# Staging of the final-norm epilogue across the next token block's output projection, with a simpler feed-forward tail for the third block

A Trainium2 kernel in Tile, reviewed for correctness before it was run.

## The reference

~~~python
import math
import jax, jax.numpy as jnp
from jax import lax
import numpy as np
D_MODEL = 1024
BATCH = 1
SEQ = 2048
DEPTH = 1
CHUNK = 64
MIX_WIDTH = D_MODEL
CONV_A_WIDTH = D_MODEL // 4
CONV_A_K = 3
CONV_B_WIDTH = D_MODEL // 4
CONV_B_K = 31
SB_HEAD_DIM = 64
SB_HEADS = (MIX_WIDTH - CONV_A_WIDTH - CONV_B_WIDTH) // SB_HEAD_DIM
SB_WIDTH = SB_HEADS * SB_HEAD_DIM
SB_BLOCK = 128
D_FF = 4 * D_MODEL
IN_COLS = 3 * CONV_A_WIDTH + 2 * CONV_B_WIDTH + 3 * SB_WIDTH
RMS_EPS = 1e-6
LN_EPS = 1e-5
kernel_name = "hymba_style_conv_stickbreaking_hybrid"
def _rmsnorm(x, g):
    xf = x.astype(jnp.float32)
    y = xf * lax.rsqrt(jnp.mean(xf * xf, axis=-1, keepdims=True) + RMS_EPS)
    return (y * g.astype(jnp.float32)).astype(x.dtype)
def _layernorm(x, g, b):
    xf = x.astype(jnp.float32)
    mu = jnp.mean(xf, axis=-1, keepdims=True)
    var = jnp.mean(jnp.square(xf - mu), axis=-1, keepdims=True)
    y = (xf - mu) * lax.rsqrt(var + LN_EPS)
    return (y * g.astype(jnp.float32) + b.astype(jnp.float32)).astype(x.dtype)
def _causal_dwconv(x, w):
    k, c = w.shape
    return lax.conv_general_dilated(
        x, w[:, None, :].astype(x.dtype),
        window_strides=(1,), padding=((k - 1, 0),),
        dimension_numbers=("NWC", "WIO", "NWC"),
        feature_group_count=c)
def _stick_breaking(q, k, v):
    t_len = q.shape[2]
    scale = 1.0 / math.sqrt(q.shape[-1])
    outs = []
    for q0 in range(0, t_len, SB_BLOCK):
        kv_len = q0 + SB_BLOCK
        qb = q[:, :, q0:kv_len]
        kb = k[:, :, :kv_len]
        vb = v[:, :, :kv_len]
        z = jnp.einsum("bhqd,bhkd->bhqk", qb, kb).astype(jnp.float32) * scale
        t_idx = q0 + jnp.arange(SB_BLOCK)[:, None]
        s_idx = jnp.arange(kv_len)[None, :]
        mask = s_idx < t_idx
        log_beta = jax.nn.log_sigmoid(z)
        log_1m = jnp.where(mask, log_beta - z, 0.0)
        suffix = lax.cumsum(log_1m, axis=3, reverse=True) - log_1m
        a = jnp.where(mask, jnp.exp(log_beta + suffix), 0.0)
        outs.append(jnp.einsum("bhqk,bhkd->bhqd", a.astype(v.dtype), vb))
    return jnp.concatenate(outs, axis=2)
def _layer(x, g_attn, w_in, w_conv_a, w_conv_b, b_conv_b, ln_b_g, ln_b_b, w_out,
           g_ffn, w_ff1, w_ff2):
    bsz, t_len, _ = x.shape
    h = _rmsnorm(x, g_attn)
    p = h @ w_in
    o0 = 0
    def take(n):
        nonlocal o0
        s = p[..., o0:o0 + n]
        o0 += n
        return s
    a_b = take(CONV_A_WIDTH)
    a_c = take(CONV_A_WIDTH)
    a_h = take(CONV_A_WIDTH)
    b_glu = take(2 * CONV_B_WIDTH)
    q = take(SB_WIDTH)
    k = take(SB_WIDTH)
    v = take(SB_WIDTH)
    y_a = a_b * _causal_dwconv(a_c * a_h, w_conv_a)
    g = b_glu[..., :CONV_B_WIDTH] * jax.nn.sigmoid(b_glu[..., CONV_B_WIDTH:])
    g = _causal_dwconv(g, w_conv_b) + b_conv_b
    y_b = jax.nn.silu(_layernorm(g, ln_b_g, ln_b_b))
    def heads(t):
        return t.reshape(bsz, t_len, SB_HEADS, SB_HEAD_DIM).transpose(0, 2, 1, 3)
    o = _stick_breaking(heads(q), heads(k), heads(v))
    y_c = o.transpose(0, 2, 1, 3).reshape(bsz, t_len, SB_WIDTH)
    x = x + jnp.concatenate([y_a, y_b, y_c], axis=-1) @ w_out
    h2 = _rmsnorm(x, g_ffn)
    x = x + jnp.square(jax.nn.relu(h2 @ w_ff1)) @ w_ff2
    return x
def setup_inputs(seed: int = 0) -> dict:
    key = jax.random.key(seed)
    ks = jax.random.split(key, 14)
    f32 = jnp.float32
    def nrm(k, shape, scale):
        return jax.random.normal(k, shape, f32) * scale
    return {
        "x": nrm(ks[0], (BATCH, SEQ, D_MODEL), 1.0),
        "g_attn": 1.0 + nrm(ks[1], (DEPTH, D_MODEL), 0.02),
        "w_in": nrm(ks[2], (DEPTH, D_MODEL, IN_COLS), D_MODEL ** -0.5),
        "w_conv_a": nrm(ks[3], (DEPTH, CONV_A_K, CONV_A_WIDTH), CONV_A_K ** -0.5),
        "w_conv_b": nrm(ks[4], (DEPTH, CONV_B_K, CONV_B_WIDTH), CONV_B_K ** -0.5),
        "b_conv_b": nrm(ks[5], (DEPTH, CONV_B_WIDTH), 0.02),
        "ln_b_g": 1.0 + nrm(ks[6], (DEPTH, CONV_B_WIDTH), 0.02),
        "ln_b_b": nrm(ks[7], (DEPTH, CONV_B_WIDTH), 0.02),
        "w_out": nrm(ks[8], (DEPTH, MIX_WIDTH, D_MODEL), MIX_WIDTH ** -0.5),
        "g_ffn": 1.0 + nrm(ks[9], (DEPTH, D_MODEL), 0.02),
        "w_ff1": nrm(ks[10], (DEPTH, D_MODEL, D_FF), D_MODEL ** -0.5),
        "w_ff2": nrm(ks[11], (DEPTH, D_FF, D_MODEL), D_FF ** -0.5),
        "g_final": 1.0 + nrm(ks[12], (D_MODEL,), 0.02),
    }
def reference(x, g_attn, w_in, w_conv_a, w_conv_b, b_conv_b, ln_b_g, ln_b_b, w_out,
              g_ffn, w_ff1, w_ff2, g_final):
    for l in range(DEPTH):
        x = _layer(x, g_attn[l], w_in[l], w_conv_a[l], w_conv_b[l], b_conv_b[l],
                   ln_b_g[l], ln_b_b[l], w_out[l], g_ffn[l], w_ff1[l], w_ff2[l])
    return _rmsnorm(x, g_final)
_drawn_inputs = setup_inputs
def setup_inputs(seed=0):
    import zlib
    import numpy as np
    out = dict(_drawn_inputs(seed))
    spreads = {}
    factors = {'g_attn': 2.87,
     'b_conv_b': 16.888,
     'ln_b_g': 64.0,
     'ln_b_b': 64.0,
     'g_ffn': 10.94,
     'g_final': 8.27}
    for name, (base, spread) in spreads.items():
        noise = np.random.default_rng([zlib.crc32(name.encode()), seed]).standard_normal(out[name].shape)
        drawn = base * np.exp(spread * noise) if base else spread * noise
        out[name] = __import__('jax').numpy.asarray(drawn.astype(out[name].dtype))
    for name, factor in factors.items():
        out[name] = (out[name] * factor).astype(out[name].dtype)
    return out
~~~

## The kernel before

This version passed the check below.

Parts that the change does not touch are left out, as marked.

~~~python
from contextlib import ExitStack
import concourse.bass as bass
import concourse.tile as tile
from concourse import mybir
from concourse.masks import make_identity
F32 = mybir.dt.float32
F32R = mybir.dt.float32r
I32 = mybir.dt.int32
AF = mybir.ActivationFunctionType
ALU = mybir.AluOpType
PSUM = bass.MemoryType.PSUM
DRAM = bass.MemoryType.DRAM
P = 128
S = 2048
D = 1024
DC = D // P
TB = 512
H = 8
HD = 64
FF = 4096
FC = FF // P
G = 4
HP = 200
LEFT = (0, 0, 0, 1, 0, 0, 0, 1)
RMS_EPS = 1e-6
LN_EPS = 1e-5
UNITS = ["G0", "G1", "A0", "A1", "A2", "K0", "K1", "Q0", "Q1", "V0", "V1"]
def f(ap):
    return ap.bitcast(F32)
class Side:
    def __init__(self, gen):
        self.gen, self.done, self.live = gen, 0.0, True
    def advance(self, upto):
        while self.live and self.done < upto:
            try:
                c = next(self.gen)
            except StopIteration:
                self.live = False
                return
            if c is None:
                return
            self.done += c
def weave(main, sides):
    done = 0.0
    sides = [(s, s.done, cost, t0, t1, last) for s, cost, t0, t1, last in sides]
# ... lines 46 to 51 left out
class Trunk:
# ... lines 53 to 67 left out
    def mm3(self, ps, items, start=True, stop=True):
        n = len(items)
        for k, (wh, wl, xh, xl) in enumerate(items):
            self.nc.tensor.matmul(ps, wh, xh, start=start and k == 0, stop=False)
        for wh, wl, xh, xl in items:
            self.nc.tensor.matmul(ps, wl, xh, start=False, stop=False)
        for k, (wh, wl, xh, xl) in enumerate(items):
            self.nc.tensor.matmul(ps, wh, xl, start=False, stop=stop and k == n - 1)
    def rsqrt(self, ss, scale, eps, cols=slice(0, 4)):
        nc, pool = self.nc, self.tiny
        y = pool.tile([P, 4], F32, name="rs_y", tag="rs_y", bufs=6)
        v = pool.tile([P, 4], F32, name="rs_v", tag="rs_v")[:, cols]
        hv = pool.tile([P, 4], F32, name="rs_h", tag="rs_h")[:, cols]
        t = pool.tile([P, 4], F32, name="rs_t", tag="rs_t")[:, cols]
# ... lines 82 to 85 left out
        else:
            nc.vector.scalar_tensor_tensor(v, ss[:, cols], scale, eps[:, cols], op0=ALU.mult, op1=ALU.add)
        nc.vector.tensor_scalar(hv, v, -0.5, None, op0=ALU.mult)
        nc.vector.tensor_scalar(yi, v.bitcast(I32), 1, None, op0=ALU.logical_shift_right)
        nc.vector.tensor_scalar(yi, yi, -1, 0x5F3759DF, op0=ALU.mult, op1=ALU.add)
        for _ in range(3):
# ... lines 92 to 107 left out
    def psum(self, name, tag):
        return self.ps.tile([P, TB], F32, name=name, tag=tag, bufs={"d": 4, "z": 2, "q": 1, "o": 1}[tag])
    def small(self, name, bufs=2):
        return self.tiny.tile([P, 4], F32, name=name, tag=name, bufs=bufs)
    def consts(self, ctx):
        nc, tc, a = self.nc, self.tc, self.a
        c = self.c = ctx.enter_context(tc.tile_pool(name="consts", bufs=1))
        self.tiny = ctx.enter_context(tc.tile_pool(name="tiny", bufs=2))
        self.ps = ctx.enter_context(tc.tile_pool(name="ps", bufs=1, space=PSUM))
        self.dr = ctx.enter_context(tc.tile_pool(name="dr", bufs=1, space=DRAM))
        self.gvec = {}
        t = c.tile([P, DC], F32, name="g_attn")
        nc.scalar.dma_start(t, a["g_attn"].rearrange("(d p) -> p d", p=P))
        self.gvec["g_attn"] = t
        self.gt = c.tile([P, 2, 30], F32, name="gt")
        self.ut = c.tile([P, 2, 2], F32, name="ut")
        nc.vector.memset(self.gt, 0.0)
        nc.vector.memset(self.ut, 0.0)
        self.ident = c.tile([P, P], F32, name="ident")
        make_identity(nc, self.ident)
        self.ones2 = c.tile([P, 2], F32, name="ones2")
        nc.vector.memset(self.ones2, 1.0)
        self.avg = c.tile([P, P], F32, name="avg")
        nc.vector.memset(self.avg, 1.0 / 256.0)
        self.KQ = self.dr.tile([H // 2, 2, P, 3, S], F32, name="KQ")
        self.VS = self.dr.tile([H, S, 2 * HD], F32, name="VS")
        self.Y = self.dr.tile([D, S], F32, name="Y")
        self.split_w = {n: self.dr.tile([k, 2, P, 2, DC // 2, P], F32, name="s_" + n) for n, k in (("w_out", DC), ("w1", FC))}
        self.split_w["w2"] = self.dr.tile([FC // G, DC // 2, P, 2, G, 2, P], F32, name="s_w2")
    def vectors(self):
        nc, tc, a, c = self.nc, self.tc, self.a, self.c
        for name in ("g_ffn", "g_final"):
            t = c.tile([P, DC], F32, name=name)
            self.dma(t, a[name].rearrange("(d p) -> p d", p=P))
            self.gvec[name] = t
        self.wa = c.tile([P, 2, 3], F32, name="wa")
        self.dma(self.wa, a["w_conv_a"].rearrange("(c p) k -> p c k", p=P))
        self.wb = c.tile([P, 2, 31], F32, name="wb")
        self.dma(self.wb, a["w_conv_b"].rearrange("(c p) k -> p c k", p=P))
        self.vb = {}
        for name in ("b_conv_b", "ln_b_g", "ln_b_b"):
            t = c.tile([P, 2], F32, name=name)
            self.dma(t, a[name].rearrange("(c p) -> p c", p=P))
            self.vb[name] = t
    def attention_consts(self, ctx):
        nc = self.nc
        c = ctx.enter_context(self.tc.tile_pool(name="aconsts", bufs=1))
        self.d1 = c.tile([P, 16, 33], F32, name="d1")
        nc.vector.memset(self.d1, 0.0)
        nc.vector.memset(self.d1[:, :, 32:33], 1.0)
    def p_pools(self, ctx):
        tc = self.tc
        self.wp = ctx.enter_context(tc.tile_pool(name="wp", bufs=1))
        self.xp = ctx.enter_context(tc.tile_pool(name="xp", bufs=1))
        self.st = ctx.enter_context(tc.tile_pool(name="st1", bufs=1))
        self.raw1 = ctx.enter_context(tc.tile_pool(name="raw1", bufs=1))
        self.mx = ctx.enter_context(tc.tile_pool(name="mx", bufs=1))
    def make_h(self, hf, tb, eng):
        nc = self.nc
        g = 2 * hf + tb
        ss = self.mx.tile([P, TB], F32, name="ss", tag="ss", bufs=2)
        for d in range(DC):
            t = self.rp.tile([P, TB], F32, name="xraw", tag="raw", bufs=self.rb)
            self.dma(t, self.a["xT"][d * P : (d + 1) * P, g * TB : (g + 1) * TB])
            gv = self.gvec["g_attn"][:, d : d + 1]
            hi = self.xp.tile([P, TB], F32R, name=f"xh{tb}_{d}", tag=f"xh{tb}", bufs=DC)
            lo = self.xp.tile([P, TB], F32R, name=f"xl{tb}_{d}", tag=f"xl{tb}", bufs=DC)
# ... lines 175 to 184 left out
    def norm_x(self, g):
        with self.tc.high_priority(offset=HP):
            self.norm_x_(g)
    def norm_x_(self, g):
# ... lines 189 to 191 left out
        R = self.mx.tile([P, TB], F32, name="R", tag="Rs", bufs=3)
        nc.scalar.activation(R, self.spread(y, tag), AF.Copy)
        self.R[g], self.rv[g] = R, y
    def w_load(self, n):
        for _ in self.w_steps(n):
            pass
    def w_steps(self, n):
        u = n % len(UNITS)
        lo = self.wp.tile([P, DC, 256], F32R, name=f"wl{n}", tag="wl", bufs=2)
        hi = self.wp.tile([P, DC, 256], F32R, name=f"wh{n}", tag="wh", bufs=2)
        for q in range(4):
            qs = slice(2 * q, 2 * q + 2)
            t = self.rp.tile([P, TB], F32, name="wraw", tag="raw", bufs=self.rb).rearrange("p (d c) -> p d c", d=2)
# ... lines 205 to 212 left out
    def p_start(self):
        nc = self.nc
        ws = [self.w_steps(0), self.w_steps(1)]
        for tb, units in ((0, (0, 1)), (1, (0,))):
            xs = self.make_h(0, tb, nc.vector)
            tiles = {(u, s): self.psum("ps_p", "dz"[tb]) for u in units for s in range(2)}
            for d in range(DC):
                next(xs)
                if tb == 0 and d % 2 == 0:
                    for w in ws:
                        next(w)
                for (u, sub), ps in tiles.items():
                    wh, wl, xh, xl = self.p_items(u, sub, tb, d)
                    nc.tensor.matmul(ps, wh, xh, start=d == 0, stop=False)
                    nc.tensor.matmul(ps, wl, xh, start=False, stop=False)
                    nc.tensor.matmul(ps, wh, xl, start=False, stop=d == DC - 1)
            for it in [xs] + ws:
                for _ in it:
                    pass
            if tb == 0:
                self.vectors()
# ... lines 234 to 236 left out
    def p_evac(self, hf, u, sub, tb, ps):
# ... lines 238 to 241 left out
        R = self.R[gtb]
        sig, ca = self.sig, self.ca
        if kind[0] == "G":
            c = u
            if sub == 0:
                t = mx.tile([P, TB], F32, name="sig", tag="sig", bufs=2)
# ... lines 248 to 251 left out
            else:
                g = mx.tile([P, 30 + TB], F32, name=f"g{c}_{gtb}", tag="g", bufs=4)
# ... lines 254 to 257 left out
        elif kind[0] == "A":
            c, role = divmod(2 * (u - 2) + sub, 3)
            if role == 0:
                t = mx.tile([P, TB], F32, name="ac", tag="sig", bufs=2)
# ... lines 262 to 264 left out
            elif role == 1:
                ub = mx.tile([P, 2 + TB], F32, name=f"u{c}_{gtb}", tag="u", bufs=2)
# ... lines 267 to 269 left out
                t = mx.tile([P, TB], F32, name="ca", tag="ca", bufs=2)
                nc.vector.tensor_scalar(t, ub[:, 0:TB], self.wa[:, c, 0:1], None, op0=ALU.mult)
                for k in (1, 2):
                    nc.vector.scalar_tensor_tensor(t, ub[:, k : k + TB], self.wa[:, c, k : k + 1], t, op0=ALU.mult, op1=ALU.add)
                nc.gpsimd.tensor_tensor(t, t, R, op=ALU.mult)
                ca[c, tb] = t
            else:
                y = self.st.tile([P, TB], F32, name="ya", tag="y", bufs=2)
                nc.vector.tensor_tensor(y, ps, ca[c, tb], op=ALU.mult)
                self.dma(self.Y[c * P : (c + 1) * P, ts], y)
        else:
            t = self.st.tile([P, TB], F32, name="kq", tag="y", bufs=2)
            nc.vector.tensor_tensor(t, ps, R, op=ALU.mult)
            hi = self.st.tile([P, TB], F32R, name="khi", tag="hi", bufs=self.sb)
            lo = self.st.tile([P, TB], F32R, name="klo", tag="lo", bufs=self.sb)
# ... lines 285 to 294 left out
    def p_v(self, hf, u, tb):
# ... lines 296 to 298 left out
        for b in range(4):
            ps = self.psum("ps_v", "d")[:, :256]
            bs = slice(b * P, (b + 1) * P)
            for d in range(DC):
                xh, xl = self.xh[tb][d][:, bs], self.xl[tb][d][:, bs]
                nc.tensor.matmul(ps, xh, hi[:, d, :], start=d == 0, stop=False)
                nc.tensor.matmul(ps, xh, lo[:, d, :], start=False, stop=False)
                nc.tensor.matmul(ps, xl, hi[:, d, :], start=False, stop=d == DC - 1)
            vt = self.st.tile([P, TB], F32R, name="vt", tag="hi", bufs=self.sb).rearrange("p (h a c) -> p h a c", h=4, a=2)
            pv = ps.rearrange("p (h c) -> p h c", h=4)
# ... lines 309 to 318 left out
    def p_half(self, hf):
# ... lines 320 to 324 left out
        for u, tb in order:
            n = hf * nu + u
            if (tb == 0 or (hf, u) == (0, 1)) and n + 1 < 2 * nu and n + 1 not in self.w:
                self.w_load(n + 1)
            if UNITS[u][0] == "V":
                yield from self.p_v(hf, u, tb)
            else:
                for sub in range(2):
                    ps = self.psum("ps_p", "d")
                    self.mm3(ps, [self.p_items(n, sub, tb, d) for d in range(DC)])
                    if 2 * hf + tb not in self.R:
                        self.norm_x(2 * hf + tb)
                    self.p_evac(hf, u, sub, tb, ps)
                    yield 5.2
            if hf == 0 and u == nu - 1:
                for _ in self.make_h(1, tb, self.nc.gpsimd):
                    pass
    def mixer_b(self, hf):
        nc = self.nc
        for tb in (2 * hf, 2 * hf + 1):
            acc = []
            for c in range(2):
                while (c, tb) not in self.g:
                    yield None
                g = self.g[c, tb]
                t = self.mx.tile([P, TB], F32, name=f"cb{c}", tag="cb", bufs=2)
                nc.vector.tensor_scalar(t, g[:, 0:TB], self.wb[:, c, 0:1], self.vb["b_conv_b"][:, c : c + 1], op0=ALU.mult, op1=ALU.add)
                for k in range(1, 31):
                    nc.vector.scalar_tensor_tensor(t, g[:, k : k + TB], self.wb[:, c, k : k + 1], t, op0=ALU.mult, op1=ALU.add)
                    if k % 3 == 0:
                        yield 1.8
                acc.append(t)
            mean = self.psum("ps_mean", "q")
            for c in range(2):
                nc.tensor.matmul(mean, self.avg, acc[c], start=c == 0, stop=c == 1)
            sqs = []
            for c in range(2):
                nc.vector.tensor_tensor(acc[c], acc[c], mean, op=ALU.subtract)
                sq = self.mx.tile([P, TB], F32, name="sq", tag="sq", bufs=2)
                nc.scalar.activation(sq, acc[c], AF.Square)
                sqs.append(sq)
            yield 1.8
# ... lines 367 to 369 left out
            R = self.spread(yv, "q")
            for c in range(2):
                gg, bb = self.vb["ln_b_g"][:, c : c + 1], self.vb["ln_b_b"][:, c : c + 1]
                nc.vector.tensor_tensor(acc[c], acc[c], R, op=ALU.mult)
                s = self.mx.tile([P, TB], F32, name="sq", tag="sq", bufs=2)
                nc.scalar.activation(s, acc[c], AF.Sigmoid, bias=bb, scale=gg)
                nc.scalar.activation(acc[c], acc[c], AF.Identity, bias=bb, scale=gg)
                y = self.st.tile([P, TB], F32, name="yb", tag="y", bufs=2)
                nc.gpsimd.tensor_tensor(y, acc[c], s, op=ALU.mult)
                self.dma(self.Y[256 + c * P : 256 + (c + 1) * P, tb * TB : (tb + 1) * TB], y)
                yield 1.8
# ... lines 381 to 383 left out
    def a_load(self, h, i):
        q0 = TB * i
        pool = self.at
        g = {"h": h, "i": i}
        t = pool.tile([P, 3, TB], F32R, name="KQd", tag="KQd", bufs=self.ab["KQd"])
# ... lines 389 to 392 left out
    def v_load(self, g):
        pool, i = self.at, g["i"]
        q0 = TB * i
        vs = self.VS[g["h"]]
        g["Vd0"] = pool.tile([P, 2, P], F32R, name="Vd0", tag="Vd0", bufs=1)
        self.load_r(g["Vd0"], vs[q0 : q0 + 256].rearrange("(p j) c -> p j c", j=2))
        g["Vd1"] = pool.tile([P, 4, P], F32R, name="Vd1", tag="Vl", bufs=self.ab["Vl"])
        self.load_r(g["Vd1"], vs[q0 : q0 + TB].rearrange("(p j) c -> p j c", j=4))
    def a_z(self, g, parts):
        nc = self.nc
        z = self.ps.tile([P, TB], F32, name="ps_z", tag="z", bufs=2)
        n = len(parts)
        for k, (keys, qc, oc) in enumerate(parts):
            nc.tensor.matmul(z[:, oc], keys, g["qh"][:, qc], start=k == 0, stop=False)
            nc.tensor.matmul(z[:, oc], keys, g["ql"][:, qc], start=False, stop=k == n - 1)
        return z
    def a_diag(self, z, n):
        nc, pool, ab = self.nc, self.at, self.ab
        t = pool.tile([P, TB], F32, name="A0", tag="A0", bufs=ab["A0"])
        om = pool.tile([P, TB], F32, name="om", tag="om", bufs=ab["om"])
# ... lines 413 to 421 left out
    def a_pass1(self, g):
        nc, pool, i = self.nc, self.at, g["i"]
        ab = self.ab
        lo, hi2 = slice(0, 256), slice(256, 512)
        def new(name, bufs, shape=(P, TB), dt=F32):
            return pool.tile(list(shape), dt, name=name, tag=name, bufs=bufs)
        if i:
            g["Kl"] = pool.tile([P, self.kmax], F32R, name="Kl", tag="Kl", bufs=self.ab["Kl"])
# ... lines 430 to 444 left out
        R = new("R", 2)
# ... lines 446 to 454 left out
        yield 1
        tot = self.a_cross_a(g, Rd, None)
        if not i:
            return
        J = 4 * i
        kl = g["Kl"][:, : TB * i].rearrange("c (p j) -> c p j", j=J)
        full = slice(0, TB)
        R = None
        for j in range(J - 1, -1, -1):
            z = self.a_z(g, [(kl[:, :, j], full, full)])
            t = new("A0", ab["A0"])
            if R is None:
                nc.scalar.activation(t, z, AF.Sigmoid, scale=0.125)
                R = new("R", 2)
                nc.scalar.activation(R, z, AF.Sigmoid, scale=-0.125)
            else:
# ... lines 471 to 475 left out
                R = Rn
# ... lines 477 to 479 left out
    def a_cross_a(self, g, R, seed):
        nc, pool = self.nc, self.at
        T = pool.tile([P, 16, 33], F32, name="T", tag="T", bufs=1)
        nc.gpsimd.memset(T[:, :, 32:33], 0.0)
        nc.vector.transpose(T[:, :, 0:32], R)
        O = pool.tile([P, 16, 33], F32, name="O", tag="O", bufs=1)
        fl = lambda x: x.rearrange("p a b -> p (a b)")[:, ::-1]
        nc.vector.tensor_tensor_scan(fl(O), fl(T), fl(self.d1), 1.0, op0=ALU.mult, op1=ALU.add)
        C = self.tiny.tile([P, 16], F32, name="C", tag="C", bufs=3)
        if seed is None:
            nc.gpsimd.memset(C[96:128], 1.0)
        else:
            nc.vector.tensor_copy(C[96:128], seed)
        for a in (2, 1, 0):
            s, d = slice(32 * a + 32, 32 * a + 64), slice(32 * a, 32 * a + 32)
            nc.vector.tensor_tensor(C[d], C[s], O[s, :, 0], op=ALU.mult)
        tot = None
        if seed is None:
            tot = self.tiny.tile([32, 16], F32, name="tot", tag="tot", bufs=2)
# ... lines 499 to 501 left out
        if seed is None:
            g["Qd"] = pool.tile([P, TB], F32, name="Qd", tag="Qd", bufs=self.ab["Qd"])
# ... lines 504 to 507 left out
    def a_pass2(self, g):
        nc, pool, i, h, ab = self.nc, self.at, g["i"], g["h"], self.ab
        self.v_load(g)
        o = self.ps.tile([P, TB], F32, name="ps_o", tag="o", bufs=1)
        if i:
            Ql = self.ps.tile([P, TB], F32, name="ps_q", tag="q", bufs=1)
            nc.vector.transpose(Ql, g["qt"])
        n = 3 + 4 * i
        Vl = None
        late = []
        for k in range(n):
            t = g["A0"][k]
            lo = pool.tile([P, TB], F32R, name="Alo", tag="Alo", bufs=self.ab["Alo"])
            hi = pool.tile([P, TB], F32R, name="Ahi", tag="Ahi", bufs=self.ab["Ahi"])
# ... lines 522 to 531 left out
            self.split(hi, lo, t, "pool")
            v = None
            if k >= 3:
                j = 4 * i - 1 - (k - 3)
                if j % 4 == 3:
                    Vl = pool.tile([P, 4, P], F32R, name="Vl", tag="Vl", bufs=ab["Vl"])
# ... lines 538 to 546 left out
        tmp = pool.tile([P, TB], F32, name="otmp", tag="om", bufs=ab["om"])[:HD]
        nc.scalar.activation(tmp, o[HD:P], AF.Copy)
        y = self.st.tile([P, TB], F32, name="yc", tag="y", bufs=self.ab["yc"])[:HD]
# ... lines 550 to 553 left out
    def a_av(self, g, o, n, k, v, hi, lo):
        nc = self.nc
        if k < 3:
            oc = slice(0, 256) if k == 0 else slice(256, 512)
            for b in range(2):
                v = g["Vd0"][:, 1 - b, :] if k == 0 else g["Vd1"][:, 5 - 2 * k - b, :]
                for x, xx in enumerate((hi, lo)):
                    nc.tensor.matmul(
                        o[:, oc],
                        v,
                        xx[:, 256 * b : 256 * b + 256],
                        start=k == 0 and b == 0 and x == 0,
                        stop=k == n - 1 and b == 1 and x == 1,
                    )
        else:
            nc.tensor.matmul(o, v, hi, start=False, stop=False)
            nc.tensor.matmul(o, v, lo, start=False, stop=k == n - 1)
    def attention(self, groups):
        prev = None
        nxt = self.a_load(*groups[0])
        for n in range(len(groups) + 1):
            g, nxt = nxt, None
            p1 = self.a_pass1(g) if g else iter(())
            p2 = self.a_pass2(prev) if prev else iter(())
            n1 = 3 + 4 * g["i"] if g else 0
            n2 = 3 + 4 * prev["i"] if prev else 0
            d1 = d2 = 0.0
            live1, live2 = g is not None, prev is not None
            loaded = False
            while live1 or live2:
                if live2 and (not live1 or d2 * max(n1, 1) <= d1 * max(n2, 1)):
                    try:
                        next(p2)
                        d2 += 1
                        yield 0.5
                    except StopIteration:
                        live2 = False
                elif live1:
                    try:
                        next(p1)
                        d1 += 1
                        yield 0.5
                    except StopIteration:
                        live1 = False
                if not loaded and self.ab["KQd"] > 1 and d1 >= n1 / 2 and n + 1 < len(groups):
                    nxt = self.a_load(*groups[n + 1])
                    loaded = True
            if not loaded and n + 1 < len(groups):
                nxt = self.a_load(*groups[n + 1])
            prev = g
    def piece(self, name, tb, t, parts, at):
        first = {"w_out": 0, "w1": 0, "w2": 1}[name]
        if tb <= first:
            for part, src in parts:
                raw = self.hp.tile([P, TB], F32, name="wraw", tag="xt", bufs=self.xb)
                self.dma(raw, src)
                self.split(part(t[:, 0]), part(t[:, 1]), raw)
        if tb == first:
            self.dma(self.split_w[name][at], t)
        elif tb > first:
            self.dma(t, self.split_w[name][at])
    def unit(self, name, c, tb, bufs):
        pieces = []
        for q in range(2):
            t = self.hp.tile([P, 2, DC // 2, P], F32R, name="w1", tag="w1", bufs=bufs)
            src = self.a[name][c][:, 4 * q : 4 * q + 4].rearrange("p d c -> p (d c)")
            self.piece(name, tb, t, [(lambda x: x.rearrange("p d c -> p (d c)"), src)], (c, q))
            pieces.append(t)
        return lambda d: (pieces[d // 4][:, 0, d % 4, :], pieces[d // 4][:, 1, d % 4, :])
    def w2_piece(self, g, q, tb, bufs):
        t = self.hp.tile([P, 2, G, 2, P], F32R, name="w2", tag="w2", bufs=bufs)
        parts = []
        for n in range(G // 2):
            part = lambda x, n=n: x[:, 2 * n : 2 * n + 2].rearrange("p u d c -> p (u d c)")
            parts.append((part, self.a["w2"][g, q, :, n]))
        self.piece("w2", tb, t, parts, (g, q))
        return t
    def square_sum(self, ss, t, d):
        nc = self.nc
        if d == 0:
            nc.scalar.activation(ss, t, AF.Square)
        else:
            sq = self.hp.tile([P, TB], F32, name="sq", tag="ot", bufs=self.ob)[:, : t.shape[1]]
            nc.scalar.activation(sq, t, AF.Square)
            nc.vector.tensor_tensor(ss, ss, sq, op=ALU.add)
    def y_order(self, tb):
        return (0, 1, 6, 7, 2, 3, 4, 5) if tb == 3 else (0, 1, 6, 2, 3, 4, 5, 7)
    def y_load(self, tb, ms):
        ts = slice(tb * TB, (tb + 1) * TB)
        for m in ms:
            t = self.hp.tile([P, TB], F32, name="yraw", tag="xt", bufs=self.xb)
            self.dma(t, self.Y[m * P : (m + 1) * P, ts])
            self.yraw[tb, m] = t
    def block(self, tb, before):
        nc, a, hp = self.nc, self.a, self.hp
        w1b, w2b = 4, 3
        ts = slice(tb * TB, (tb + 1) * TB)
        w1, w2, nw2 = {}, {}, [0]
        def need1(c):
            if c < FC and c not in w1:
                w1[c] = self.unit("w1", c, tb, w1b)
        def need_out(c):
            if c < DC and c not in wu:
                wu[c] = self.unit("w_out", c, tb, w1b)
        def need2(n):
            for k in range(nw2[0], min(n + 1, FC + 4 * (tb == 3))):
                w2[k] = self.w2_piece(min(k // 4, FC // G - 1), k % 4, tb, w2b)
                nw2[0] = k + 1
        hh, hl, acc = [None] * DC, [None] * DC, [None] * DC
        yh, yl = [None] * DC, [None] * DC
        wu = {}
        for k, m in enumerate(self.y_order(tb)):
            if (tb, m) not in self.yraw:
                self.y_load(tb, [m])
            if k == 0:
                need_out(0)
            if m >= 6:
                yh[m], yl[m] = (hp.tile([P, TB], F32R, name="y" + e, tag="f" + e, bufs=G + 1) for e in "hl")
            elif m % 2 == 0:
                y2 = hp.tile([P, 2, G, 2, P], F32R, name="y2", tag="w2", bufs=w2b).rearrange("p a (m u) d c -> p a m (u d c)", m=2)
                for k in range(2):
                    yh[m + k], yl[m + k] = y2[:, 0, k], y2[:, 1, k]
            self.split(yh[m], yl[m], self.yraw[tb, m])
        ss = hp.tile([P, TB], F32, name="ss", tag="ss", bufs=2)
        xts, pss = {}, {}
        def x2(d):
            t = self.ha.tile([P, TB], F32, name=f"acc{d}", tag=f"acc{d}", bufs=1)
            nc.vector.tensor_tensor(t, pss[d], xts[d], op=ALU.add)
            acc[d] = t
            gv = self.gvec["g_ffn"][:, d : d + 1]
            hh[d] = self.ha.tile([P, TB], F32R, name="hh", tag="hh", bufs=DC)
            hl[d] = self.ha.tile([P, TB], F32R, name="hl", tag="hl", bufs=DC)
            nc.scalar.activation(hh[d], t, AF.Copy, scale=gv)
            nc.vector.scalar_tensor_tensor(hl[d], t, gv, f(hh[d]), op0=ALU.mult, op1=ALU.subtract)
            self.square_sum(ss, t, d)
        for d in range(DC):
            xts[d] = hp.tile([P, TB], F32, name="xt", tag="xt", bufs=self.xb)
            self.dma(xts[d], a["xT"][d * P : (d + 1) * P, ts])
            need_out(d + 1)
            w = wu.pop(d)
            pss[d] = self.psum("ps_x2", "d")
            self.mm3(pss[d], [(*w(m), yh[m], yl[m]) for m in self.y_order(tb)])
            if d == 1:
                before()
                x2(0)
            if d > 0:
                x2(d)
            yield 5.2
        need1(0)
        fh, fl = {}, {}
        def ffn1(c):
            need1(c + 1)
            w = w1.pop(c)
            ps = self.psum("ps_u", "d")
            for q in range(2):
                self.mm3(ps, [(*w(d), hh[d], hl[d]) for d in range(4 * q, 4 * q + 4)], start=q == 0, stop=q == 1)
            nc.scalar.activation(ps, ps, AF.Relu)
            nc.scalar.activation(ps, ps, AF.Square)
            if tb >= 2 and c > FC - G:
                hi = self.at.tile([P, TB], F32R, name="fh", tag="Ahi", bufs=self.ab["Ahi"])
                lo = self.at.tile([P, TB], F32R, name="fl", tag="Alo", bufs=self.ab["Alo"])
            else:
                hi = hp.tile([P, TB], F32R, name="fh", tag="fh", bufs=G + 1)
                lo = hp.tile([P, TB], F32R, name="fl", tag="fl", bufs=G + 1)
            nc.scalar.activation(hi, ps, AF.Copy)
            nc.vector.tensor_tensor(lo, ps, f(hi), op=ALU.subtract)
            fh[c], fl[c] = hi, lo
            yield 5.2
        def ffn2(g, cols=slice(0, TB), ahead=0, again=0):
            cs = range(g * G, (g + 1) * G)
            def items(d):
                n = 4 * (g + again) + d // 2
                need2(n)
                t = w2[n]
                return [(t[:, 0, c % G, d % 2], t[:, 1, c % G, d % 2], fh[c][:, cols], fl[c][:, cols]) for c in cs]
            begun = []
            for d in range(ahead):
                begun.append(self.psum("ps_y", "d")[:, cols])
                self.mm3(begun[d], items(d)[:-1], stop=False)
            for d in range(DC):
                if d < ahead:
                    ps = begun[d]
                    self.mm3(ps, items(d)[-1:], start=False)
                else:
                    ps = self.psum("ps_y", "d")[:, cols]
                    self.mm3(ps, items(d))
                nc.vector.tensor_tensor(acc[d][:, cols], acc[d][:, cols], ps, op=ALU.add)
                if g == FC // G - 1:
                    self.square_sum(ss2[:, cols], acc[d][:, cols], d)
                yield 0.65 * G
                if d % 2:
                    need2(4 * (g + again) + d // 2 + w2b)
        yield from ffn1(0)
        need2(0)
        mt = self.small("mt")
        nc.vector.tensor_scalar(mt, self.colsum([ss], "d"), 1.0 / D, RMS_EPS, op0=ALU.mult, op1=ALU.add)
        em = self.small("em")
        nc.vector.scalar_tensor_tensor(em, mt, RMS_EPS, mt, op0=ALU.mult, op1=ALU.mult)
        ms = hp.tile([P, TB], F32, name="ms", tag="ss", bufs=2)
        nc.scalar.activation(ms, self.spread(mt, "d"), AF.Copy)
        for d in range(DC):
            nc.vector.tensor_tensor(acc[d], acc[d], ms, op=ALU.mult)
        ss2 = hp.tile([P, TB], F32, name="ss2", tag="ss", bufs=2)
        for c in range(1, FC):
            yield from ffn1(c)
            if c < w2b:
                need2(c)
            if c % G == 0 and not (tb >= 2 and c == FC - G):
                yield from ffn2(c // G - 1)
        if tb >= 2:
            yield from ffn2(FC // G - 2)
        if tb < 3:
            self.attend(tb + 1)
            self.y_load(tb + 1, self.y_order(tb + 1)[: self.xb])
            yield from ffn2(FC // G - 1, ahead=2)
            self.end = lambda: self.finish(tb, acc, ss2, em)
        else:
            left, right = slice(0, TB // 2), slice(TB // 2, TB)
            yield from ffn2(FC // G - 1, left)
            fin = self.finish_(tb, acc, ss2, em, left)
            with self.tc.high_priority(offset=HP):
                for n, _ in enumerate(ffn2(FC // G - 1, right, again=1)):
                    for _ in range(LEFT[n]):
                        next(fin, None)
            self.end = lambda: (self.finish(tb, acc, ss2, em, right), list(fin))
    def finish(self, *args):
        with self.tc.high_priority(offset=HP):
            for _ in self.finish_(*args):
                pass
    def finish_(self, tb, acc, ss2, em, cols=slice(0, TB)):
        nc, a, hp = self.nc, self.a, self.hp
        ts = slice(tb * TB + cols.start, tb * TB + cols.stop)
        bs = range(cols.start // P, cols.stop // P)
        b = slice(bs[0], bs[-1] + 1)
        y = self.rsqrt(self.colsum([ss2], "d", bs), 1.0 / D, em, b)
        yield
        R = self.spread(y, "d", bs)
        yield
        for d in range(DC):
            t = acc[d] if tb == 3 else hp.tile([P, TB], F32, name="ot", tag="ot", bufs=self.ob)
            t = t[:, cols]
            nc.vector.scalar_tensor_tensor(t, acc[d][:, cols], self.gvec["g_final"][:, d : d + 1], R[:, cols], op0=ALU.mult, op1=ALU.mult)
            (nc.scalar if tb == 3 and d % 2 else nc.sync).dma_start(a["out"][d * P : (d + 1) * P, ts], t)
            yield
    def build(self):
        tc = self.tc
        with ExitStack() as ctx:
            self.consts(ctx)
            self.attention_consts(ctx)
            self.g, self.u, self.w, self.R, self.rv, self.sig, self.ca, self.ss, self.yraw = ({} for _ in range(9))
            with ExitStack() as c1:
                self.p_pools(c1)
                self.w_eng = "dve"
                self.sb = 2
                self.xl = [[None] * DC for _ in range(2)]
                self.xh = [[None] * DC for _ in range(2)]
                with tc.tile_pool(name="raw0", bufs=1) as self.rp:
                    self.rb = 21
                    self.p_start()
                self.rp = self.raw1
                self.rb = 5
                self.at = c1.enter_context(tc.tile_pool(name="at1", bufs=1))
                self.ab = dict(KQd=1, Kl=1, A0=5, om=2, Qd=1, Alo=2, Ahi=2, Vl=1, late=1, yc=2)
                weave(self.p_half(0), [(Side(self.mixer_b(0)), 83, 20, 225, True)])
                self.heads = {}
                a0 = Side(self.attention([(h, 0) for h in range(H)]))
                weave(self.p_half(1), [(Side(self.mixer_b(1)), 90, 0, 200, True), (a0, 28, 0, 220, True)])
            with ExitStack() as c2:
                self.at = c2.enter_context(tc.tile_pool(name="at2", bufs=1))
                self.st = c2.enter_context(tc.tile_pool(name="st2", bufs=1))
                self.ha = c2.enter_context(tc.tile_pool(name="ha", bufs=1))
                self.hp = c2.enter_context(tc.tile_pool(name="hp", bufs=1))
                self.xb = 5
                self.ob = 2
                self.kmax = 1536
                self.ab = dict(KQd=1, Kl=1, A0=15, om=2, Qd=1, Alo=3, Ahi=3, Vl=2, late=2, yc=1)
                at = Side(self.attention([(h, i) for i in (1, 2, 3) for h in range(H)]))
                self.heads = {}
                def attend(i):
                    while self.heads.get(i, 0) < H:
                        at.advance(at.done + 1)
                self.attend = attend
                self.end = lambda: None
                for tb in range(4):
                    weave(self.block(tb, self.end), [(at, (92, 85, 99)[tb], 45, 365 if tb < 2 else 345, False)] if tb < 3 else [])
                self.end()
_VECS = ["g_attn", "w_conv_a", "w_conv_b", "b_conv_b", "ln_b_g", "ln_b_b", "g_ffn", "g_final"]
def kernel(**inputs):
    import numpy as np
    import concourse.bacc as _bacc
    from concourse.bass_utils import run_bass_kernel_spmd as _run
    def lay(x):
        return np.ascontiguousarray(x)
    x = np.asarray(inputs["x"])
    w_in = np.asarray(inputs["w_in"])[0]
    cols = []
    for c in (0, 128):
        cols += [np.arange(1024 + c, 1152 + c), np.arange(768 + c, 896 + c)]
    for c in (0, 128):
        cols += [np.arange(256 + c, 384 + c), np.arange(512 + c, 640 + c), np.arange(c, 128 + c)]
    cols += [np.arange(1792, 2304), np.arange(1280, 1792), np.arange(2304, 2816)]
    w_in = w_in[:, np.concatenate(cols)]
    arrays = {
        "xT": lay(x[0].T),
        "w_in": lay(w_in.reshape(DC, P, len(UNITS), 256).transpose(2, 1, 0, 3)),
        "w_out": lay(np.asarray(inputs["w_out"])[0].reshape(DC, P, DC, P).transpose(2, 1, 0, 3)),
        "w1": lay(np.asarray(inputs["w_ff1"])[0].reshape(DC, P, FC, P).transpose(2, 1, 0, 3)),
        "w2": lay(np.asarray(inputs["w_ff2"])[0].reshape(FC // G, G // 2, 2, P, DC // 2, 2, P).transpose(0, 4, 3, 1, 2, 5, 6)).reshape(
            FC // G, DC // 2, P, G // 2, TB
        ),
        "g_attn": lay(np.asarray(inputs["g_attn"])[0]),
        "w_conv_a": lay(np.asarray(inputs["w_conv_a"])[0].T),
        "w_conv_b": lay(np.asarray(inputs["w_conv_b"])[0].T),
        "b_conv_b": lay(np.asarray(inputs["b_conv_b"])[0]),
        "ln_b_g": lay(np.asarray(inputs["ln_b_g"])[0]),
        "ln_b_b": lay(np.asarray(inputs["ln_b_b"])[0]),
        "g_ffn": lay(np.asarray(inputs["g_ffn"])[0]),
        "g_final": lay(np.asarray(inputs["g_final"])),
    }
    nc = _bacc.Bacc("TRN2", target_bir_lowering=False, num_devices=1)
    a = {}
    for name, v in arrays.items():
        a[name] = nc.dram_tensor(f"in_{name}", v.shape, F32, kind="ExternalInput").ap()
    a["out"] = nc.dram_tensor("outT", (D, S), F32, kind="ExternalOutput").ap()
    with tile.TileContext(nc, schedule_with_timeline_sim=True) as tc:
        Trunk(tc, a).build()
    r = _run(nc, [{f"in_{k}": v for k, v in arrays.items()}], core_ids=[0])
    return lay(r.results[0]["outT"].T).reshape(1, S, D)
~~~

## The change

The final RMSNorm of a token block used to be emitted in one piece inside the next block's output projection. The change passes it on as a generator. The column sum and the rsqrt chain are issued after the second projection group, and the broadcast, scaling and output DMAs after the fourth, all at raised priority, so that TensorE has projection work while VectorE computes the rsqrt. Block 2 now uses the ordinary feed-forward order and the ordinary `fh`/`fl` buffers, with the attention weave shortened to match. The last block finishes its own output inside its generator.

~~~diff
--- before.py
+++ after.py
@@ -692,10 +692,15 @@
             need_out(d + 1)
             w = wu.pop(d)
             pss[d] = self.psum("ps_x2", "d")
             self.mm3(pss[d], [(*w(m), yh[m], yl[m]) for m in self.y_order(tb)])
+            with self.tc.high_priority(offset=HP):
+                if d == 1:
+                    next(before, None)
+                elif d == 3:
+                    for _ in before:
+                        pass
             if d == 1:
-                before()
                 x2(0)
             if d > 0:
                 x2(d)
             yield 5.2
@@ -708,9 +713,9 @@
             for q in range(2):
                 self.mm3(ps, [(*w(d), hh[d], hl[d]) for d in range(4 * q, 4 * q + 4)], start=q == 0, stop=q == 1)
             nc.scalar.activation(ps, ps, AF.Relu)
             nc.scalar.activation(ps, ps, AF.Square)
-            if tb >= 2 and c > FC - G:
+            if tb == 3 and c > FC - G:
                 hi = self.at.tile([P, TB], F32R, name="fh", tag="Ahi", bufs=self.ab["Ahi"])
                 lo = self.at.tile([P, TB], F32R, name="fl", tag="Alo", bufs=self.ab["Alo"])
             else:
                 hi = hp.tile([P, TB], F32R, name="fh", tag="fh", bufs=G + 1)
@@ -757,26 +762,28 @@
         for c in range(1, FC):
             yield from ffn1(c)
             if c < w2b:
                 need2(c)
-            if c % G == 0 and not (tb >= 2 and c == FC - G):
+            if c % G == 0 and not (tb == 3 and c == FC - G):
                 yield from ffn2(c // G - 1)
-        if tb >= 2:
+        if tb == 3:
             yield from ffn2(FC // G - 2)
         if tb < 3:
             self.attend(tb + 1)
             self.y_load(tb + 1, self.y_order(tb + 1)[: self.xb])
             yield from ffn2(FC // G - 1, ahead=2)
-            self.end = lambda: self.finish(tb, acc, ss2, em)
+            self.end = self.finish_(tb, acc, ss2, em)
         else:
             left, right = slice(0, TB // 2), slice(TB // 2, TB)
             yield from ffn2(FC // G - 1, left)
             fin = self.finish_(tb, acc, ss2, em, left)
             with self.tc.high_priority(offset=HP):
                 for n, _ in enumerate(ffn2(FC // G - 1, right, again=1)):
                     for _ in range(LEFT[n]):
                         next(fin, None)
-            self.end = lambda: (self.finish(tb, acc, ss2, em, right), list(fin))
+            self.finish(tb, acc, ss2, em, right)
+            for _ in fin:
+                pass
     def finish(self, *args):
         with self.tc.high_priority(offset=HP):
             for _ in self.finish_(*args):
                 pass
@@ -832,12 +839,11 @@
                 def attend(i):
                     while self.heads.get(i, 0) < H:
                         at.advance(at.done + 1)
                 self.attend = attend
-                self.end = lambda: None
+                self.end = iter(())
                 for tb in range(4):
-                    weave(self.block(tb, self.end), [(at, (92, 85, 99)[tb], 45, 365 if tb < 2 else 345, False)] if tb < 3 else [])
-                self.end()
+                    weave(self.block(tb, self.end), [(at, (92, 85, 99)[tb], 45, 365 if tb < 2 else 320, False)] if tb < 3 else [])
 _VECS = ["g_attn", "w_conv_a", "w_conv_b", "b_conv_b", "ln_b_g", "ln_b_b", "g_ffn", "g_final"]
 def kernel(**inputs):
     import numpy as np
     import concourse.bacc as _bacc
~~~

## The check

The check is the build for the chip, then a run in the instruction-level simulator with its race detector on. The run must end, and the outputs must be finite and agree with the reference within bounds. The ways it can end:

A. it passes
B. a data race: two accesses to the same memory (SBUF, PSUM or DRAM) that nothing orders, a PSUM bank conflict among them
C. a semaphore race: a wait that different increments can meet, or an increment or clear that is not ordered with a wait and can change what the wait sees
D. deadlock or hang: instructions wait on each other for ever, whether the build finds the cycle, the simulator stops, or the run times out
E. NaN or inf turns up in an output or on the way
F. wrong values: finite, but they differ from the reference by more than the check allows
G. a read of memory that was never written or still holds another tile's data, or an access out of bounds
H. the build refuses the kernel: no space, an operand or instruction that the hardware rules do not allow, or a check of the builder such as low-precision accumulation
I. the chip stops the program with an error

## The review, before the run

**Least trusted: `before` resumed at `d == 3`, after `x2(0)`, `x2(1)` and `x2(2)`.** The generator belongs to the previous block. Its second part reads that block's `acc[d][:, cols]` for all eight d. The new block's `x2(d)` allocates `self.ha.tile(..., tag=f"acc{d}", bufs=1)`. New `acc0` therefore cannot take its slot until the old `acc0` has had its last read, the `scalar_tensor_tensor` in `finish_`.

The old code called the whole `before()` ahead of `x2(0)`, so those reads came first. Now three new accumulators precede them in code order. The release still waits for every reader, so nothing is overwritten. The question is whether the epilogue can run while `x2(0..2)` wait.

**PSUM tag "d", 4 slots.** `psum` gives d 4, z 2, q 1 and o 1. That is all eight banks described in the Trainium skill's "PSUM — Partial Sum Buffer", so there is no spare. First writes in code order for tb = 1 are:
- `pss[0]`, `pss[1]`, colsum, `pss[2]`: four slots.
- `pss[3]`: takes the colsum slot once rsqrt has read it.
- spread: needs a fifth slot.

`pss[0]` is freed only by `tensor_tensor(t, pss[d], xts[d])` in `x2(0)`. That instruction writes new `acc0`, which waits for the old `acc0`. The old `acc0` waits for the finish instruction that reads `R`, and `R` is the spread tile. `pss[1]` and `pss[2]` are held the same way, and `x2(3)` is emitted only after the epilogue. The cycle is closed. The old order, `pss[0]`, `pss[1]`, colsum, spread, fitted exactly.

**Tag "ot", `self.ob = 2`.** There is a second cycle. `square_sum` for d = 1 and d = 2 takes `ot` tiles ahead of the finish loop's `ot` tiles. The `sq` of `x2(1)` needs new `acc1`, hence the finish read of old `acc1`. That instruction writes an `ot` tile which comes later in the same tag's order.

**Can priority rescue it?** `high_priority(offset=HP)` lets ready work move forward. First writes within one tag keep code order, however, so spread cannot pass `pss[3]`, and the finish `ot` tiles cannot pass `sq`. The kernel's own `LEFT` interleave, which places colsum by hand among `ps_y` groups and spread after the last of them, relies on that order. Block 0 is safe because `before` is `iter(())`; block 1 is the first to meet the cycle.

**Checked and found safe:**
- `finish_` receives the old `acc` list, and each `block` call builds new lists, so no wrong tile is named.
- `ss`, two slots: the new `ss` takes the slot of `ms` while `ss2` is still live.
- `em` and `mt` have two buffers and `rs_y` six, enough for the delayed rsqrt.
- `self.end` is read when `self.block(tb, self.end)` is created, after the previous block has set it.
- tb == 2 now takes `fh`/`fl` from `hp` with G + 1 = 5 buffers, in the same `ffn1`/`ffn2` order as tb 0 and 1. The `w2` index sequence is unchanged.
- tb == 3 still finishes the right half and then drains `fin`, in the same order as before.
- `345` to `320` changes only weave pacing; `self.attend(tb + 1)` still forces all heads before `y_load`.
- No arithmetic, dtype or layout changes.

Cross-engine ordering is generated from tile accesses, so a race is unlikely. The fault shows when slots are assigned during the build.

Chances: A 11%, B 1%, C 1%, D 82%, E 0%, F 1%, G 2%, H 2%, I 0%.

Forecast: D

## The result

The version deadlocked.

~~~text
DeadlockException: Deadlock detected!
Tile xt_10924 (needed by I-10925, InstDMACopy from kernel.py::60) is waiting for a slot of tag 'xt' (without tag= or offset=, a tile's tag is its name) of pool 'hp' (bufs=5); all of that tag's slots are held by xt_10675, xt_10706, xt_10775, xt_10815, xt_10884.
Tile acc0_10759 (needed by I-10760, InstTensorTensor from kernel.py::681) is waiting for a slot of tag 'acc0' (without tag= or offset=, a tile's tag is its name) of pool 'ha' (bufs=1); all of that tag's slots are held by acc0_5529.
Tile acc1_10766 (needed by I-10767, InstTensorTensor from kernel.py::681) is waiting for a slot of tag 'acc1' (without tag= or offset=, a tile's tag is its name) of pool 'ha' (bufs=1); all of that tag's slots are held by acc1_5536.
Tile ps_R_10846 (needed by I-10847, InstMatmult from kernel.py::106) is waiting for a slot of tag 'd' of pool 'ps' (bufs=4); all of that tag's slots are held by ps_x2_10681, ps_x2_10712, ps_x2_10781, ps_x2_10821.
Tile acc2_10806 (needed by I-10807, InstTensorTensor from kernel.py::681) is waiting for a slot of tag 'acc2' (without tag= or offset=, a tile's tag is its name) of pool 'ha' (bufs=1); all of that tag's slots are held by acc2_5584.
Tile acc3_10875 (needed by I-10876, InstTensorTensor from kernel.py::681) is waiting for a slot of tag 'acc3' (without tag= or offset=, a tile's tag is its name) of pool 'ha' (bufs=1); all of that tag's slots are held by acc3_5632.
Tile w1_10926 (needed by I-10927, InstDMACopy from kernel.py::60) is waiting for a slot of tag 'w1' (without tag= or offset=, a tile's tag is its name) of pool 'hp' (bufs=4); all of that tag's slots are held by w1_10817, w1_10819, w1_10886, w1_10888.
If the tiles on a line above must be live at the same time, raise bufs= for their tag or give some of them another tag.
  line 884, in kernel: with tile.TileContext(nc, schedule_with_timeline_sim=True) as tc:
~~~

## The repair

A later version passed the same check. Against the failing version:

~~~diff
--- before.py
+++ after.py
@@ -690,24 +690,25 @@
             xts[d] = hp.tile([P, TB], F32, name="xt", tag="xt", bufs=self.xb)
             self.dma(xts[d], a["xT"][d * P : (d + 1) * P, ts])
             need_out(d + 1)
             w = wu.pop(d)
             pss[d] = self.psum("ps_x2", "d")
             self.mm3(pss[d], [(*w(m), yh[m], yl[m]) for m in self.y_order(tb)])
             with self.tc.high_priority(offset=HP):
                 if d == 1:
                     next(before, None)
-                elif d == 3:
+                elif d == 2:
                     for _ in before:
                         pass
-            if d == 1:
+            if d == 2:
                 x2(0)
-            if d > 0:
+                x2(1)
+            if d > 1:
                 x2(d)
             yield 5.2
         need1(0)
         fh, fl = {}, {}
         def ffn1(c):
             need1(c + 1)
             w = w1.pop(c)
             ps = self.psum("ps_u", "d")
             for q in range(2):
~~~

## Why

**Order of first writes.** `before` is `iter(())` for tb = 0, so tb = 1 is the first block that resumes a real epilogue. Tiles of one tag get their slots in the order in which the code first writes them. In the failing version the relevant order for tb = 1 is:

1. `pss[0]` (d = 0) and `pss[1]` (d = 1).
2. At d = 1: `next(before, None)`, which emits the column sum and the rsqrt, then `x2(0)` and `x2(1)`.
3. At d = 2: `pss[2]`, then `x2(2)`.
4. At d = 3: `pss[3]`, then `for _ in before`, which emits the spread `R` and the eight `scalar_tensor_tensor` instructions that read the old `acc[d][:, cols]`, then `x2(3)`.

The message agrees with this count. `acc0_10759` and `acc1_10766` lie between the second and the third `ps_x2` tile, `acc2_10806` lies before the fourth, and `ps_R_10846` comes after all four. The four holders are therefore `pss[0]` to `pss[3]`.

**The cycle.** Tag "d" has four slots. `pss[0]`, `pss[1]`, the column sum and `pss[2]` fill them. `pss[3]` then takes the slot that the column sum frees, and `ps_R_10846`, later in code, finds all four held by `ps_x2` tiles.

Each `pss[d]` is freed by `nc.vector.tensor_tensor(t, pss[d], xts[d], op=ALU.add)`, which writes a new `acc{d}` tile with `bufs=1`. New `acc0_10759` waits for `acc0_5529`. That is the previous block's accumulator: earlier in code as a tile, but its last reader is a finish instruction that stands after `ps_R_10846` and reads `R`. So `R` waits for `pss[0]`, `pss[0]` for new `acc0`, new `acc0` for the finish read, and the finish read for `R`. The lines for `acc1`, `acc2` and `acc3` are the same arm.

The `xt` and `w1` lines come from later projection trips backed up behind the cycle. `xt` is full because `x2` has released none of `xts`.

`high_priority` does not help, since first writes within one tag keep code order, so it cannot move `R` ahead of `pss[3]`. More `bufs` for "d" is not available either, unless another tag gives up a bank. The tags use 4 + 2 + 1 + 1 = 8 banks, and the Trainium skill's "PSUM — Partial Sum Buffer" gives eight banks per partition.

**The repair.** Draining `before` at `elif d == 2` puts `R` ahead of `pss[3]`. The order becomes `pss[0]`, `pss[1]`, column sum, `pss[2]`, `R`, and `R` takes the column sum's slot. The finish reads then run and free the old accumulators. After that `x2(0)` can run, and `pss[3]` takes a bank that `R` or an `x2` frees. This removes the PSUM cycle.

Moving `x2(0)` and `x2(1)` after the drain restores the earlier rule that the old `acc` is read before the new one is written in code order. It also removes a second ordering knot in tag "ot" (`self.ob = 2`). The `sq` of `x2(1)` was first written ahead of the finish `ot` tiles, yet needs new `acc1`, which needs a finish read that itself writes an `ot` tile.

By the slot rule, deferring `x2` alone with the drain left at d = 3 would still deadlock, and moving the drain alone would leave the "ot" knot. Neither was run separately. The repair is a cure: no check is relaxed and the dependences can be satisfied.

The changes for tb = 2 (`fh`/`fl`, `ffn2` order), the pacing 345 to 320 and the last block's inline finish stay in the passing version, so they are not the cause.

**Not settled.** The message does not name "ot", so that second cycle is read from the code only.

## On a chip

Nothing reaches a chip, because the cycle is found while slots are assigned inside `tile.TileContext` and no program comes out. This rests on the tool message; no run shows what a program forced past this point would do.

## The review in hindsight

The review was right in both letter and mechanism. The deciding step was listing the tag "d" tiles in order of first write for tb = 1 and reaching "spread: needs a fifth slot", then following `pss[0]` through new `acc0` and old `acc0` back to `R`. The message shows exactly that: four `ps_x2` holders, `ps_R` waiting, and the `acc` tags waiting on the old block's tiles. Its remark that `pss[3]` takes the slot of the column sum is confirmed by the fourth holder.

One claim goes further than the run. "There is a second cycle" in tag "ot" is stated as fact; it follows from the order of first writes, but no "ot" line appears in the message, and the shown repair removes both knots together.

## What to carry to other kernels

When an epilogue that still reads a single-buffered tile is delayed into the next trip, list every tile first written between its old place and its new one, tag by tag, against `bufs`. Check whether the new trip's writer of that tile also holds a slot that the epilogue needs. Keep the last reads of the old tile ahead in code of the first write of the new one, and remember that raised priority adds no slots. Where the PSUM tags already add up to eight banks, `bufs` of one tag can grow only at the cost of another, so look first at the order, or at which tag the waiting tile takes.
